# Hybrid layer of gated short convolution and causal attention with output projection

A Trainium2 kernel in Tile, and a series of changes to it. Each change is traced through the code, then its result is given.

The kernel walks 160 weight pieces in one unrolled loop: 48 "A" pieces for q, k and v, 80 "B" pieces for the attention gate and the convolution streams, and 32 "Y" pieces for the output projection. DMAs fill `raw` tiles, ScalarE and VectorE split each into a high part `wh` and a low part `wl`, and TensorE accumulates three products per piece into `acc`, which has two buffers of two PSUM banks each; the last "Y" unit accumulates in three `aux` tiles instead. All later steps (norms, transposes, one causal 256-token attention block per head, convolution, gating) are booked with `at` into numbered slots and run after that slot's matmuls, using four one-bank `aux` tiles. High and low halves of k and of the second q half live in `yh` and `yl` until the gated outputs replace them. Recorded dependencies between tile accesses order the engines, and a reused slot waits for every access to its previous tile.

## The reference

~~~python
import jax, jax.numpy as jnp
from jax import lax
import numpy as np
D_MODEL = 2048
BATCH = 1
SEQ = 256
DEPTH = 1
D_CONV = D_MODEL // 2
CONV_GROUPS = 16
CONV_WIDTH = 3
D_ATTN = D_MODEL - D_CONV
N_HEADS = 8
HEAD_DIM = D_ATTN // N_HEADS
D_MIX = D_CONV + D_ATTN
D_IN = 4 * D_CONV + 4 * D_ATTN
MOBA_BLOCK = 256
MOBA_TOPK = 3
Q_CHUNK = 64
EPS = 1e-6
kernel_name = "hymba_conv_moba_hybrid"
def rms_norm(x, gain):
    xf = x.astype(jnp.float32)
    y = xf * lax.rsqrt(jnp.mean(xf * xf, axis=-1, keepdims=True) + EPS)
    return (y * gain.astype(jnp.float32)).astype(x.dtype)
def short_gated_conv(h, b_gate, c_gate, conv_w):
    seq = h.shape[1]
    u = c_gate * h
    u_pad = jnp.pad(u, ((0, 0), (CONV_WIDTH - 1, 0), (0, 0)))
    conv = u_pad[:, 0:seq] * conv_w[0]
    for tap in range(1, CONV_WIDTH):
        conv = conv + u_pad[:, tap:tap + seq] * conv_w[tap]
    return b_gate * conv
def moba_attention(q, k, v):
    bsz, n_heads, seq, hd = q.shape
    n_blocks = -(-seq // MOBA_BLOCK)
    pad = n_blocks * MOBA_BLOCK - seq
    k_pad = jnp.pad(k, ((0, 0), (0, 0), (0, pad), (0, 0)))
    v_pad = jnp.pad(v, ((0, 0), (0, 0), (0, pad), (0, 0)))
    k_blocks = k_pad.reshape(bsz, n_heads, n_blocks, MOBA_BLOCK, hd)
    v_blocks = v_pad.reshape(bsz, n_heads, n_blocks, MOBA_BLOCK, hd)
    k_mean = jnp.mean(k_blocks.astype(jnp.float32), axis=3)
    k_sel = min(MOBA_TOPK, n_blocks)
    scale = hd ** -0.5
    n_chunks = seq // Q_CHUNK
    q_chunks = q.reshape(bsz, n_heads, n_chunks, Q_CHUNK, hd).transpose(2, 0, 1, 3, 4)
    b_idx = jnp.arange(bsz)[:, None, None]
    h_idx = jnp.arange(n_heads)[None, :, None]
    block_ids = jnp.arange(n_blocks)
    slot_ids = jnp.arange(k_sel)
    key_offsets = jnp.arange(MOBA_BLOCK)
    def chunk_fn(args):
        ci, q_blk = args
        start = ci * Q_CHUNK
        own = start // MOBA_BLOCK
        q_pos = start + jnp.arange(Q_CHUNK)
        gate = jnp.einsum('bhqd,bhnd->bhqn', q_blk.astype(jnp.float32), k_mean)
        gate = jnp.where(block_ids < own, gate, -jnp.inf)
        _, sel = lax.top_k(gate, k_sel)
        sel_valid = slot_ids < own
        k_own = lax.dynamic_index_in_dim(k_blocks, own, axis=2, keepdims=False)
        v_own = lax.dynamic_index_in_dim(v_blocks, own, axis=2, keepdims=False)
        s_own = jnp.einsum('bhqd,bhkd->bhqk', q_blk, k_own).astype(jnp.float32) * scale
        k_pos = own * MOBA_BLOCK + key_offsets
        s_own = jnp.where(k_pos[None, :] <= q_pos[:, None], s_own, -jnp.inf)
        scores = []
        for slot in range(k_sel):
            k_g = k_blocks[b_idx, h_idx, sel[..., slot]]
            s = jnp.einsum('bhqd,bhqkd->bhqk', q_blk, k_g).astype(jnp.float32) * scale
            scores.append(jnp.where(sel_valid[slot], s, -jnp.inf))
        scores.append(s_own)
        probs = jax.nn.softmax(jnp.concatenate(scores, axis=-1), axis=-1).astype(v.dtype)
        out = jnp.einsum('bhqk,bhkd->bhqd', probs[..., k_sel * MOBA_BLOCK:], v_own)
        for slot in range(k_sel):
            v_g = v_blocks[b_idx, h_idx, sel[..., slot]]
            p_slot = probs[..., slot * MOBA_BLOCK:(slot + 1) * MOBA_BLOCK]
            out = out + jnp.einsum('bhqk,bhqkd->bhqd', p_slot, v_g)
        return out.astype(q.dtype)
    outs = lax.map(chunk_fn, (jnp.arange(n_chunks), q_chunks))
    return outs.transpose(1, 2, 0, 3, 4).reshape(bsz, n_heads, seq, hd)
def setup_inputs(seed: int = 0) -> dict:
    key = jax.random.key(seed)
    ks = jax.random.split(key, 9)
    x = jax.random.normal(ks[0], (BATCH, SEQ, D_MODEL), jnp.float32)
    norm_gain = 1.0 + 0.1 * jax.random.normal(ks[1], (DEPTH, D_MODEL), jnp.float32)
    w_in = jax.random.normal(ks[2], (DEPTH, D_MODEL, D_IN), jnp.float32) * D_MODEL ** -0.5
    conv_w = jax.random.normal(ks[3], (DEPTH, CONV_WIDTH, D_CONV), jnp.float32) * CONV_WIDTH ** -0.5
    q_norm_gain = 1.0 + 0.1 * jax.random.normal(ks[4], (DEPTH, HEAD_DIM), jnp.float32)
    k_norm_gain = 1.0 + 0.1 * jax.random.normal(ks[5], (DEPTH, HEAD_DIM), jnp.float32)
    conv_out_gain = 1.0 + 0.1 * jax.random.normal(ks[6], (DEPTH, D_CONV), jnp.float32)
    attn_out_gain = 1.0 + 0.1 * jax.random.normal(ks[7], (DEPTH, D_ATTN), jnp.float32)
    w_out = jax.random.normal(ks[8], (DEPTH, D_MIX, D_MODEL), jnp.float32) * D_MIX ** -0.5
    return {"x": x, "norm_gain": norm_gain, "w_in": w_in, "conv_w": conv_w,
            "q_norm_gain": q_norm_gain, "k_norm_gain": k_norm_gain,
            "conv_out_gain": conv_out_gain, "attn_out_gain": attn_out_gain, "w_out": w_out}
def reference(x, norm_gain, w_in, conv_w, q_norm_gain, k_norm_gain, conv_out_gain, attn_out_gain, w_out):
    bsz, seq, _ = x.shape
    split_points = [D_CONV, 2 * D_CONV, 3 * D_CONV, 4 * D_CONV,
                    4 * D_CONV + D_ATTN, 4 * D_CONV + 2 * D_ATTN, 4 * D_CONV + 3 * D_ATTN]
    for layer in range(DEPTH):
        h = rms_norm(x, norm_gain[layer])
        proj = jnp.einsum('bsd,de->bse', h, w_in[layer])
        h_conv, b_gate, c_gate, z_conv, q, k, v, z_attn = jnp.split(proj, split_points, axis=-1)
        y_conv = short_gated_conv(h_conv, b_gate, c_gate, conv_w[layer])
        y_conv = rms_norm(y_conv, conv_out_gain[layer]) * jax.nn.silu(z_conv)
        q = rms_norm(q.reshape(bsz, seq, N_HEADS, HEAD_DIM), q_norm_gain[layer]).transpose(0, 2, 1, 3)
        k = rms_norm(k.reshape(bsz, seq, N_HEADS, HEAD_DIM), k_norm_gain[layer]).transpose(0, 2, 1, 3)
        v = v.reshape(bsz, seq, N_HEADS, HEAD_DIM).transpose(0, 2, 1, 3)
        y_attn = moba_attention(q, k, v).transpose(0, 2, 1, 3).reshape(bsz, seq, D_ATTN)
        y_attn = rms_norm(y_attn, attn_out_gain[layer]) * jax.nn.silu(z_attn)
        y = jnp.concatenate([y_conv, y_attn], axis=-1)
        x = x + jnp.einsum('bse,ed->bsd', y, w_out[layer])
    return x
_drawn_inputs = setup_inputs
def setup_inputs(seed=0):
    import zlib
    import numpy as np
    out = dict(_drawn_inputs(seed))
    spreads = {}
    factors = {}
    for name, (base, spread) in spreads.items():
        noise = np.random.default_rng([zlib.crc32(name.encode()), seed]).standard_normal(out[name].shape)
        drawn = base * np.exp(spread * noise) if base else spread * noise
        out[name] = __import__('jax').numpy.asarray(drawn.astype(out[name].dtype))
    for name, factor in factors.items():
        out[name] = (out[name] * factor).astype(out[name].dtype)
    return out
~~~

## The kernel

This version passes the check below.

~~~python
from contextlib import ExitStack
import numpy as np
import concourse.bass as bass
import concourse.tile as tile
from concourse import mybir
from concourse._compat import with_exitstack
from concourse.masks import make_identity
F32 = mybir.dt.float32
FR = mybir.dt.float32r
BF16 = mybir.dt.bfloat16
AF = mybir.ActivationFunctionType
OP = mybir.AluOpType
AX = mybir.AxisListType
P = 128
SEQ = 256
NT = SEQ // P
DM = 2048
KT = DM // P
DG = 1024
CW = 512
HD = 128
NH = DG // HD
HPC = CW // HD
GW = 2 * P
NG = DG // GW
GPT = GW // P
EPS = 1e-6
MASKED = -3.0e38
A_ORDER = [(name, c) for c in range(DG // CW) for name in "qkv"]
B_ORDER = [("a", g) for g in range(NG)] + [(name, g) for g in range(NG) for name in "hcbz"]
FIRST = {name: n * DG for n, name in enumerate("hbczqkva")}
G_Q, G_K, G_C, G_A, C_W = 0, 1, 2, 10, 18
NPAR = C_W + 3 * DG // P
LEAD = 3
LOADS = LEAD + 3
SINGLE = 4
NWARM = 10
SHIFT, UNSHIFTED = 16, (3, KT // 2)
@with_exitstack
def hybrid_layer(ctx: ExitStack, tc: tile.TileContext, xT, x, w_a, w_b, w_out, par, out):
    nc = tc.nc
    cst = ctx.enter_context(tc.tile_pool(name="cst", bufs=1))
    wp = ctx.enter_context(tc.tile_pool(name="wp", bufs=LEAD + 2))
    tp = ctx.enter_context(tc.tile_pool(name="tp", bufs=1))
    ps = ctx.enter_context(tc.tile_pool(name="ps", bufs=1, space=bass.MemoryType.PSUM))
    ctx.enter_context(tc.manual_schedule())
    def t2k(shape=(CW,)):
        n = int(np.prod(shape))
        t = tp.tile([P, CW + 64], F32, name="t2k", bufs=12)[:, :n]
        return t.rearrange("p (a b) -> p a b", a=shape[0]) if len(shape) > 1 else t
    def aux():
        return ps.tile([P, CW], F32, name="aux", bufs=4)
    cst.tile([P, 224], F32, name="pad_front")
    xs = cst.tile([P, KT, 2, SEQ], FR, name="xs")
    yh = cst.tile([P, KT, SEQ], FR, name="yh")
    yl = cst.tile([P, KT, SEQ], FR, name="yl")
    prm = cst.tile([P, NPAR], F32, name="prm")
    warm = cst.tile([P, P], BF16, name="warm")
    nc.vector.memset(warm, 0.0)
    a = aux()
    for i in range(NWARM):
        nc.tensor.matmul(a.rearrange("p (a b) -> p a b", b=P), warm, warm[:, None, :].to_broadcast([P, CW // P, P]),
                         start=i == 0, stop=i == NWARM - 1)
    spark = cst.tile([P, 1], F32, name="spark")
    neg_half = cst.tile([P, NT * HPC], F32, name="neg_half")
    nc.gpsimd.memset(neg_half, -0.5)
    cst.tile([P, 16], F32, name="pad_ones")
    ones = cst.tile([P, P], FR, name="ones")
    nc.vector.tensor_scalar(ones, warm, 1.0, None, op0=OP.add)
    ident = cst.tile([P, P], F32, name="ident")
    make_identity(nc, ident)
    msk = cst.tile([P, 3, P], F32, name="msk")
    nc.gpsimd.memset(msk, 0.0)
    for b in (0, 2):
        nc.gpsimd.affine_select(out=msk[:, b], in_=msk[:, b], compare_op=OP.is_ge, fill=MASKED, base=0,
                                pattern=[[-1, P]], channel_multiplier=1)
    todo = {}
    def at(slot, f, *args):
        todo.setdefault(slot, []).append((f, args))
    def then(slot, f, g, *args):
        r = f(*args)
        at(slot, g, *args, r)
    def by_parts(acc, stationary, moving, first, last):
        (sh, sl), (mh, ml) = stationary, moving
        nc.tensor.matmul(acc, sh, mh, start=first, stop=False)
        nc.tensor.matmul(acc, sh, ml, start=False, stop=False)
        nc.tensor.matmul(acc, sl, mh, start=False, stop=last)
    def rsqrt(dst, ms):
        nc.gpsimd.tensor_tensor(dst, ms, neg_half[:, :ms.shape[-1]], op=OP.pow)
    sums = {}
    def add_squares(key, src):
        sq = tp.tile([P, CW], F32, name="sq", bufs=2)
        nc.scalar.activation(sq.rearrange("p (a t) -> p a t", a=2), src, AF.Square)
        if key not in sums:
            s = sums[key] = cst.tile([P, SEQ], F32, name="sums_" + key)
            nc.vector.tensor_add(s, sq[:, :SEQ], sq[:, SEQ:])
        else:
            for i in range(2):
                nc.vector.tensor_add(sums[key], sums[key], sq[:, i * SEQ:(i + 1) * SEQ])
    def split_rows(src):
        hi, lo = (tp.tile([P, SEQ], FR, name=n, bufs=1) for n in ("row_h", "row_l"))
        nc.scalar.activation(hi, src, AF.Copy)
        nc.vector.tensor_tensor(lo, src, hi.bitcast(F32), op=OP.subtract)
        return hi, lo
    def partition_sums(hi, lo):
        a = aux()
        nc.tensor.matmul(a[:, :SEQ], ones, hi, start=True, stop=False)
        nc.tensor.matmul(a[:, :SEQ], ones, lo, start=False, stop=True)
        return a
    def by_token(dst, a):
        for t in range(NT):
            d = tp.tile([P, P], F32, name="diag", bufs=2)
            nc.vector.tensor_tensor_reduce(out=d, in0=a[:, t * P:(t + 1) * P], in1=ident, scale=1.0, scalar=0.0,
                                           op0=OP.mult, op1=OP.add, accum_out=dst[:, t:t + 1])
    def token_sums(slot, key, f):
        def summed(a):
            ms = tp.tile([P, NT], F32, name="ms_t", bufs=2)
            by_token(ms, a)
            f(ms)
        at(slot, lambda: at(slot + 2, lambda hl=split_rows(sums[key]): at(slot + 3, summed, partition_sums(*hl))))
    x_raw = {}
    def load_xT(k, n):
        if k % 2 == 0:
            x_raw[k // 2] = t2k((2, SEQ + 1))
        (nc.sync if k else nc.scalar).dma_start(x_raw[k // 2][:, k % 2:k % 2 + n], xT[:, k:k + n])
        if k == 0:
            nc.scalar.activation(spark, warm[:, :1], AF.Copy)
    def split_x(k):
        src, g = x_raw[k // 2][:, k % 2, :SEQ], x_raw[k // 2][:, k % 2, SEQ:]
        nc.scalar.activation(xs[:, k, 0], src, AF.Copy, scale=g)
        nc.vector.scalar_tensor_tensor(xs[:, k, 1], src, g, xs[:, k, 0].bitcast(F32), op0=OP.mult, op1=OP.subtract)
    rx = cst.tile([P, NT], F32, name="rx")
    rxb = cst.tile([P, SEQ], F32, name="rxb")
    rx2b = cst.tile([P, SEQ], F32, name="rx2b")
    def x_rms(ms):
        nc.vector.tensor_scalar(ms, ms, 1.0 / DM, EPS, op0=OP.mult, op1=OP.add)
        rsqrt(rx, ms)
    def x_diagonal():
        d = t2k((SEQ,))
        for t in range(NT):
            nc.vector.tensor_scalar(d[:, t * P:(t + 1) * P], ident, rx[:, t:t + 1], None, op0=OP.mult)
        return d
    def x_rowed(a):
        nc.scalar.activation(rxb, a[:, :SEQ], AF.Copy)
        nc.scalar.activation(rx2b, a[:, :SEQ], AF.Square)
    qk_0, v_sb, sq, ssq_h, r_h, qn = {}, {}, {}, {}, {}, {}
    oT = cst.tile([P, NH, SEQ], F32, name="oT")
    scale = HD ** -0.5
    def head_squares(key, t, acc):
        sq[key, t] = tp.tile([P, HPC, HD], F32, name="sq", bufs=2)
        nc.scalar.activation(sq[key, t], acc, AF.Square)
    def head_sums(key):
        ssq_h[key] = tp.tile([P, NT, HPC], F32, name="ssq", bufs=2)
        for t in range(NT):
            nc.vector.tensor_reduce(ssq_h[key][:, t], sq.pop((key, t)), axis=AX.X, op=OP.add)
    def head_rms(key):
        ssq = ssq_h[key]
        for t in range(NT):
            nc.vector.tensor_scalar(ssq[:, t], ssq[:, t], rx[:, t:t + 1], rx[:, t:t + 1], op0=OP.mult, op1=OP.mult)
        r_h[key] = tp.tile([P, NT, HPC], F32, name="r", bufs=2)
        ms = tp.tile([P, NT * HPC], F32, name="ms", bufs=2)
        nc.vector.tensor_scalar(ms, ssq.rearrange("p t h -> p (t h)"), 1.0 / HD, EPS, op0=OP.mult, op1=OP.add)
        rsqrt(r_h[key].rearrange("p t h -> p (t h)"), ms)
    def head_norm(key, t, acc):
        f = tp.tile([P, HPC], F32, name="f", bufs=2)
        nc.vector.tensor_scalar(f, r_h[key][:, t], rx[:, t:t + 1], None, op0=OP.mult)
        qn[key, t] = t2k((HPC, HD))
        nc.vector.tensor_mul(qn[key, t], acc.rearrange("p (h d) -> p h d", h=HPC),
                             f[:, :, None].to_broadcast([P, HPC, HD]))
    def head_transposes(key, t, col):
        a = aux()
        for i in range(HPC):
            nc.tensor.transpose(a[:, i * P:(i + 1) * P], qn[key, t][:, i], ident)
        return a
    def k_parts(c):
        return (y[:, c * HPC:(c + 1) * HPC] for y in (yh, yl))
    def q1_parts(c):
        n = HPC * P // SEQ
        return (y[:, KT // 2 + c * n:KT // 2 + (c + 1) * n].rearrange("p a (b t) -> p (a b) t", t=P) for y in (yh, yl))
    def head_transposed(key, t, col, a):
        (name, c), src, g = key, a.rearrange("d (h t) -> d h t", h=HPC), prm[:, col:col + 1]
        if t == 0:
            qk_0[key] = tp.tile([P, HPC, P], F32, name="qk_0", bufs=4)
            nc.scalar.activation(qk_0[key], src, AF.Copy, scale=g)
        if name == "k":
            hi, lo = (y[:, :, t * P:(t + 1) * P] for y in k_parts(c))
        elif t == 1:
            hi, lo = q1_parts(c)
        else:
            return
        nc.scalar.activation(hi, src, AF.Copy, scale=g)
        nc.vector.scalar_tensor_tensor(lo, src, g, hi.bitcast(F32), op0=OP.mult, op1=OP.subtract)
    sc, mx, pr, pT, den = {}, {}, {}, {}, {}
    def scores(h):
        c, i = divmod(h, HPC)
        a = sc[h] = aux()
        nc.tensor.matmul(a[:, :P], qk_0["q", c][:, i], qk_0["k", c][:, i], start=True, stop=True)
        by_parts(a[:, P:3 * P], [q[:, i] for q in q1_parts(c)], [k[:, i] for k in k_parts(c)], True, True)
    parts = ((0, slice(0, P)), (1, slice(P, 3 * P)))
    def mask(h):
        s = pr[h] = tp.tile([P, 3 * P], F32, name="s", bufs=3)
        mx[h] = tp.tile([P, NT], F32, name="mx", bufs=2)
        m = msk.rearrange("p b k -> p (b k)")
        for t, sl in parts:
            nc.vector.tensor_tensor_reduce(out=s[:, sl], in0=sc[h][:, sl], in1=m[:, sl], scale=-scale, scalar=3.0e38,
                                           op0=OP.add, op1=OP.min, accum_out=mx[h][:, t:t + 1])
    def exponent(h):
        p = tp.tile([P, 3 * P], F32, name="p", bufs=3)
        den[h] = tp.tile([P, NT], F32, name="den", bufs=2)
        for t, sl in parts:
            nc.scalar.activation(p[:, sl], pr[h][:, sl], AF.Exp, scale=-1.0, bias=mx[h][:, t:t + 1],
                                 accum_out=den[h][:, t:t + 1])
        pr[h] = p
    def normalize(h):
        rden = tp.tile([P, NT], F32, name="rden", bufs=2)
        nc.vector.reciprocal(rden, den[h])
        for t, sl in parts:
            nc.vector.tensor_scalar(pr[h][:, sl], pr[h][:, sl], rden[:, t:t + 1], None, op0=OP.mult)
    def p_transposes(h):
        a = pT[h] = aux()
        for b in range(3):
            nc.tensor.transpose(a[:, b * P:(b + 1) * P], pr[h][:, b * P:(b + 1) * P], ident)
    def p_transposed(h):
        a, (hi, lo) = pT[h], (tp.tile([P, SEQ], FR, name=n, bufs=2) for n in ("pTh", "pTl"))
        p1 = tp.tile([P, P], F32, name="pT1", bufs=2)
        pT[h] = hi, lo, p1
        nc.scalar.activation(hi, a[:, :SEQ], AF.Copy)
        nc.vector.tensor_tensor(lo, a[:, :SEQ], hi.bitcast(F32), op=OP.subtract)
        nc.scalar.activation(p1, a[:, SEQ:3 * P], AF.Copy)
    def attend(h):
        c, i = divmod(h, HPC)
        a = sc[h] = aux()
        vh, vl, v1 = (v[:, i * HD:(i + 1) * HD] for v in v_sb[c])
        hi, lo, p1 = pT[h]
        by_parts(a[:, :SEQ], (vh, vl), (hi, lo), True, False)
        nc.tensor.matmul(a[:, P:SEQ], v1, p1, start=False, stop=True)
    def attended(h):
        nc.scalar.activation(oT[:, h], sc[h][:, :SEQ], AF.Copy)
    def split_y(y, kt, col):
        for i in range(GPT):
            src, g = y[:, i], prm[:, col + i:col + i + 1]
            nc.scalar.activation(yh[:, kt + i], src, AF.Copy, scale=g)
            nc.vector.scalar_tensor_tensor(yl[:, kt + i], src, g, yh[:, kt + i].bitcast(F32),
                                           op0=OP.mult, op1=OP.subtract)
    r_a = cst.tile([P, NT], F32, name="r_a")
    r_c = cst.tile([P, NT], F32, name="r_c")
    cst.tile([P, 88], F32, name="pad_end")
    def a_rms(ms):
        nc.vector.tensor_scalar(ms, ms, 1.0 / DG, EPS, op0=OP.mult, op1=OP.add)
        rsqrt(r_a, ms)
    def c_rms(ms):
        nc.vector.tensor_mul(ms, ms, rx)
        nc.vector.tensor_mul(ms, ms, rx)
        nc.vector.tensor_scalar(ms, ms, 1.0 / DG, EPS, op0=OP.mult, op1=OP.add)
        rsqrt(r_c, ms)
    def c_rms2():
        nc.vector.tensor_mul(r_c, r_c, rx)
    h_sb, u_sb, cv, yc, z_sb = {}, {}, {}, {}, {}
    def by_channel(rows):
        return rows[:, None, :].to_broadcast([P, GPT, SEQ])
    def added(acc):
        d = t2k((GPT, SEQ))
        nc.scalar.activation(d, acc[:, :, SEQ:], AF.Copy)
        nc.vector.tensor_add(d, acc[:, :, :SEQ], d)
        return d
    def h_done(g, acc):
        h_sb[g] = added(acc)
    def h_scaled(g):
        nc.vector.tensor_mul(h_sb[g], h_sb[g], by_channel(rx2b))
    def c_done(g, acc):
        u_sb[g] = added(acc)
        nc.vector.tensor_mul(u_sb[g], u_sb[g], h_sb[g])
    def conv(g):
        cv[g] = t2k((GPT, SEQ))
        for i in range(GPT):
            w = [prm[:, C_W + tap * (DG // P) + g * GPT + i:][:, :1] for tap in range(3)]
            nc.scalar.activation(cv[g][:, i], u_sb[g][:, i], AF.Copy, scale=w[2])
            for s in (1, 2):
                d = cv[g][:, i, s:]
                nc.vector.scalar_tensor_tensor(d, u_sb[g][:, i, :SEQ - s], w[2 - s], d, op0=OP.mult, op1=OP.add)
    def b_done(g, acc):
        yc[g] = added(acc)
        nc.vector.tensor_mul(yc[g], yc[g], cv[g])
    def z_done(g, acc):
        z_sb[g] = added(acc)
        nc.vector.tensor_mul(z_sb[g], z_sb[g], by_channel(rxb))
    def z_silu(g):
        nc.scalar.activation(z_sb[g], z_sb[g], AF.Silu)
    def z_gate(g, o, kt, col):
        y = z_sb[g]
        nc.vector.tensor_mul(y, y, o)
        split_y(y, kt + g * GPT, col + g * GPT)
    def v_done(c, t, acc):
        r = rx[:, t:t + 1]
        if t == 0:
            hi, lo = v_sb[c] = [tp.tile([P, CW], FR, name=n, bufs=2) for n in ("vh", "vl")]
            nc.scalar.activation(hi, acc, AF.Copy, scale=r)
            nc.vector.scalar_tensor_tensor(lo, acc, r, hi.bitcast(F32), op0=OP.mult, op1=OP.subtract)
        else:
            v_sb[c].append(tp.tile([P, CW], F32, name="v1", bufs=2))
            nc.scalar.activation(v_sb[c][2], acc, AF.Copy, scale=r)
    def finish_a(name, c, acc, e):
        key, col = (name, c), G_Q if name == "q" else G_K
        late = X_RMS if (name, c) == A_ORDER[0] else 0
        for t in range(NT):
            if name == "v":
                at(e + 1, v_done, c, t, acc[:, t])
            else:
                at(e + 1, head_squares, key, t, acc[:, t])
                at(max(e + 4 + t, late + 2 ), head_norm, key, t, acc[:, t])
                at(max(e + 6, late + 4) + t, then, max(e + 7, late + 5) + t, head_transposes, head_transposed, key, t, col)
        if name != "v":
            at(e + 2, head_sums, key)
            at(max(e + 2, late + 1), head_rms, key)
            return
        for i in range(HPC):
            h, b = c * HPC + i, e + 2 + 2 * i
            for d, f in enumerate((scores, mask, exponent, normalize, p_transposes, p_transposed, attend, attended)):
                at(b + d, f, h)
    def finish_b(name, g, acc, e):
        if name == "a":
            at(e + 1, z_done, g, acc)
            at(e + 2, z_silu, g)
            at(A_DONE + 2 * g, lambda: z_gate(g, oT[:, g * GPT:(g + 1) * GPT], KT // 2, G_A))
        elif name == "h":
            at(e + 1, h_done, g, acc)
            at(e + 2, h_scaled, g)
        elif name == "c":
            at(e + 1, c_done, g, acc)
            at(e + 2, conv, g)
        elif name == "b":
            at(e + 1, b_done, g, acc)
            at(e + 2, lambda: add_squares("c", yc[g]))
        else:
            at(e + 1, z_done, g, acc)
            at(e + 2, z_silu, g)
            at(e + 3, lambda: z_gate(g, yc[g], 0, G_C))
    units = [("A", n, w_a[n], KT) for n in range(len(A_ORDER))] + [("B", n, w_b[n], KT) for n in range(len(B_ORDER))]
    units += [("Y", (n, k), w_out[n, :, k:k + KT // 2], KT // 2) for k in (KT // 2, 0) for n in range(DM // CW)]
    pieces = []
    for kind, n, w, kts in units:
        pk, cols = (4, GW) if kind == "B" else (2, CW)
        pieces += [(kind, n, w[:, k:k + pk], k, k + pk == kts, pk, cols) for k in range(0, kts, pk)]
    raws, ws = {}, {}
    def load(j):
        if j >= len(pieces):
            return
        _, _, src, _, _, pk, cols = pieces[j]
        raw = raws[j] = wp.tile([P, pk, cols], F32, name="raw", bufs=LEAD)
        if j < SINGLE:
            for i in range(2):
                if j == 0 or i == 0:
                    load_xT(2 * j + i, 1 if j == 0 else 2)
                nc.sync.dma_start(raw[:, i:i + 1], src[:, i:i + 1])
            return
        if j == SINGLE:
            nc.sync.dma_start(prm, par)
        if j < KT // 2:
            load_xT(2 * j, 2)
        nc.sync.dma_start(raw, src)
    def split(j):
        if j >= len(pieces):
            return
        raw = raws.pop(j)
        kind, n, _, k, _, pk, _ = pieces[j]
        shift = SHIFT if kind == "B" and (n, k) != UNSHIFTED else 0
        wh, wl = (wp.tile([P, 2 * CW + 64], FR, name=m)[:, o:o + 2 * CW].rearrange("p (k c) -> p k c", k=pk)
                  for m, o in (("wh", shift), ("wl", 0)))
        ws[j] = (wh, wl)
        if j < SINGLE:
            for i in range(2):
                if j + i == 0:
                    nc.vector.tensor_copy(wh[:, i], raw[:, i])
                else:
                    nc.scalar.activation(wh[:, i], raw[:, i], AF.Copy)
                nc.vector.tensor_tensor(wl[:, i], raw[:, i], wh[:, i].bitcast(F32), op=OP.subtract)
                split_x(2 * j + i)
            return
        if j < KT // 2:
            for i in range(2):
                split_x(2 * j + i)
        nc.scalar.activation(wh, raw, AF.Copy)
        nc.vector.tensor_tensor(wl, raw, wh.bitcast(F32), op=OP.subtract)
    def by_chan(acc, k, w, i, first, last):
        for b in range(GPT):
            wh, wl = (a[:, i, b * P:(b + 1) * P] for a in w)
            nc.tensor.matmul(acc[:, b], wh, xs[:, k].rearrange("p s t -> p (s t)"), start=first, stop=False)
            nc.tensor.matmul(acc[:, b, :SEQ], wl, xs[:, k, 0], start=False, stop=last)
    res = {}
    def load_res(n):
        for t in range(NT):
            r = res[n, t] = t2k()
            nc.sync.dma_start(r, x[t * P:(t + 1) * P, n * CW:(n + 1) * CW])
    def gather(n, t, acc, r, cols=slice(0, CW)):
        d = res[n, t][:, cols]
        nc.vector.scalar_tensor_tensor(d, acc, r[:, t:t + 1], d, op0=OP.mult, op1=OP.add)
    def store(n, t, eng, cols=slice(0, CW)):
        eng.dma_start(out[t * P:(t + 1) * P, n * CW + cols.start:n * CW + cols.stop], res[n, t][:, cols])
    ends = {}
    for j, (kind, n, _, _, last, _, _) in enumerate(pieces):
        if last:
            ends[kind, n] = j
    for j in range(KT // 2):
        at(j + 1, lambda j=j: add_squares("x", x_raw[j][:, :, :SEQ]))
    X_RMS = KT // 2 + 4
    token_sums(X_RMS - 3, "x", x_rms)
    e1 = ends["A", 2]
    at(e1, lambda: at(e1 + 1, lambda hl=split_rows(x_diagonal()): at(e1 + 2, x_rowed, partition_sums(*hl))))
    A_DONE = max(ends["A", len(A_ORDER) - 1] + 18, ends["B", NG - 1] + 3)
    for g in range(NG):
        at(ends["A", len(A_ORDER) - 1] + 12 + 2 * g, lambda g=g: add_squares("a", oT[:, g * GPT:(g + 1) * GPT]))
    e = ends["B", len(B_ORDER) - 2]
    token_sums(e, "a", a_rms)
    token_sums(e + 3, "c", c_rms)
    at(e + 7, c_rms2)
    for j in range(LOADS):
        load(j)
    for j in range(LEAD):
        split(j)
    acc = None
    for j, (kind, n, _, k, last, pk, _) in enumerate(pieces):
        load(j + LOADS)
        split(j + LEAD)
        if k == 0:
            acc = ps.tile([P, 2, CW], F32, name="acc", bufs=2)
        w = ws.pop(j)
        if kind == "B":
            for i in range(pk):
                by_chan(acc, k + i, w, i, k + i == 0, last and i == pk - 1)
            if last:
                finish_b(*B_ORDER[n], acc, j)
        elif kind == "A":
            for i in range(pk):
                if j < SINGLE:
                    for n, (s, m) in enumerate(((0, 0), (0, 1), (1, 0))):
                        for t in range(NT):
                            nc.tensor.matmul(acc[:, t], xs[:, k + i, s, t * P:(t + 1) * P], w[m][:, i],
                                             start=k + i == 0 and n == 0, stop=False)
                    continue
                for t in range(NT):
                    tok = slice(t * P, (t + 1) * P)
                    by_parts(acc[:, t], [xs[:, k + i, s, tok] for s in range(2)], [a[:, i] for a in w], k + i == 0,
                             last and i == pk - 1)
            if last:
                finish_a(*A_ORDER[n], acc, j)
        else:
            n, k0 = n
            tail = k0 == 0 and n == DM // CW - 1
            if tail and k == 0:
                acc = {(t, c): aux() for t in range(NT) for c in range(1 + t)}
            if k0 and k == 0:
                at(j, load_res, n)
            if not tail:
                order = [(i, t, slice(0, CW), acc[:, t]) for i in range(pk) for t in range(NT)]
            else:
                order = [(i, t, slice(c * CW // (1 + t), (c + 1) * CW // (1 + t)), acc[t, c][:, :CW // (1 + t)])
                         for t, c in acc for i in range(pk)]
            for i, t, c, ac in order:
                tok = slice(t * P, (t + 1) * P)
                by_parts(ac, [y[:, k0 + k + i, tok] for y in (yh, yl)], [a[:, i, c] for a in w], k + i == 0,
                         last and i == pk - 1)
                if tail and last and i == pk - 1:
                    gather(n, t, ac, r_c, c)
                    store(n, t, nc.sync, c)
            if last and not tail:
                for t in range(NT):
                    at(j + 1, gather, n, t, acc[:, t], r_a if k0 else r_c)
                    if not k0:
                        at(j + 1, store, n, t, nc.gpsimd)
        for f, args in todo.pop(j, ()):
            f(*args)
    assert not todo, sorted(todo)
def kernel(**inputs):
    import concourse.bacc as bacc
    from concourse.bass_utils import run_bass_kernel_spmd
    a = {n: np.asarray(v) for n, v in inputs.items()}
    x = np.ascontiguousarray(a["x"][0])
    def columns(w, firsts, width):
        w = w.reshape(KT, P, -1)
        return np.ascontiguousarray(np.stack([w[:, :, f:f + width].transpose(1, 0, 2) for f in firsts]))
    def by_partition(v):
        return v.reshape(-1, P).T
    par = np.ascontiguousarray(np.concatenate(
        [by_partition(a[n][0]) for n in ("q_norm_gain", "k_norm_gain", "conv_out_gain", "attn_out_gain")]
        + [by_partition(a["conv_w"][0, tap]) for tap in range(3)], axis=1))
    arrays = {
        "xT": np.ascontiguousarray(np.concatenate([x.reshape(SEQ, KT, P).transpose(2, 1, 0),
                                                   by_partition(a["norm_gain"][0])[:, :, None]], axis=2)),
        "x": x,
        "w_a": columns(a["w_in"][0], [FIRST[name] + c * CW for name, c in A_ORDER], CW),
        "w_b": columns(a["w_in"][0], [FIRST[name] + g * GW for name, g in B_ORDER], GW),
        "w_out": columns(a["w_out"][0], range(0, DM, CW), CW),
        "par": par,
    }
    nc = bacc.Bacc("TRN2", target_bir_lowering=False, num_devices=1)
    args = [nc.dram_tensor(f"in_{n}_dram", v.shape, mybir.dt.from_np(v.dtype), kind="ExternalInput").ap()
            for n, v in arrays.items()]
    o = nc.dram_tensor("out_dram", (SEQ, DM), F32, kind="ExternalOutput").ap()
    with tile.TileContext(nc) as tc:
        hybrid_layer(tc, *args, o)
    r = run_bass_kernel_spmd(nc, [{f"in_{n}_dram": v for n, v in arrays.items()}], core_ids=[0])
    return r.results[0]["out_dram"].reshape(1, SEQ, DM)
~~~

## The check

Each version is built for the chip and then run in the instruction-level simulator with its race detector on. The run must end, and the outputs must be finite and agree with the reference within bounds. A version can fail by a data race (a PSUM bank conflict among them), a semaphore race, a deadlock, NaN or inf, wrong values, a read of memory that it has not written, or a refusal by the build. The simulator fills memory that was never written with NaN and refuses most reads of bytes that still belong to an earlier tile. Tile gives a tile its slot at its first write; tiles of one tag take their slots in the order in which the code first writes them, while other ready work may be reordered; a deadlock over slots is found when the kernel is built.

## Change 1, to the kernel above

~~~diff
--- before.py
+++ after.py
@@ -193,9 +193,12 @@
     sc, mx, pr, pT, den = {}, {}, {}, {}, {}
     def scores(h):
         c, i = divmod(h, HPC)
-        a = sc[h] = aux()
-        nc.tensor.matmul(a[:, :P], qk_0["q", c][:, i], qk_0["k", c][:, i], start=True, stop=True)
-        by_parts(a[:, P:3 * P], [q[:, i] for q in q1_parts(c)], [k[:, i] for k in k_parts(c)], True, True)
+        for d in range(2):
+            a = sc[h + d] = aux()
+            nc.tensor.matmul(a[:, :P], qk_0["q", c][:, i + d], qk_0["k", c][:, i + d], start=True, stop=True)
+        for d in range(2):
+            by_parts(sc[h + d][:, P:3 * P], [q[:, i + d] for q in q1_parts(c)], [k[:, i + d] for k in k_parts(c)], True,
+                     True)
     parts = ((0, slice(0, P)), (1, slice(P, 3 * P)))
     def mask(h):
         s = pr[h] = tp.tile([P, 3 * P], F32, name="s", bufs=3)
@@ -229,11 +232,15 @@
         nc.scalar.activation(p1, a[:, SEQ:3 * P], AF.Copy)
     def attend(h):
         c, i = divmod(h, HPC)
-        a = sc[h] = aux()
-        vh, vl, v1 = (v[:, i * HD:(i + 1) * HD] for v in v_sb[c])
-        hi, lo, p1 = pT[h]
-        by_parts(a[:, :SEQ], (vh, vl), (hi, lo), True, False)
-        nc.tensor.matmul(a[:, P:SEQ], v1, p1, start=False, stop=True)
+        for whole in (False, True):
+            for d in range(2):
+                vh, vl, v1 = (v[:, (i + d) * HD:(i + d + 1) * HD] for v in v_sb[c])
+                hi, lo, p1 = pT[h + d]
+                if not whole:
+                    sc[h + d] = aux()
+                    by_parts(sc[h + d][:, :SEQ], (vh, vl), (hi, lo), True, False)
+                else:
+                    nc.tensor.matmul(sc[h + d][:, P:SEQ], v1, p1, start=False, stop=True)
     def attended(h):
         nc.scalar.activation(oT[:, h], sc[h][:, :SEQ], AF.Copy)
     def split_y(y, kt, col):
@@ -308,15 +315,17 @@
             else:
                 at(e + 1, head_squares, key, t, acc[:, t])
                 at(max(e + 4 + t, late + 2 ), head_norm, key, t, acc[:, t])
-                at(max(e + 6, late + 4) + t, then, max(e + 7, late + 5) + t, head_transposes, head_transposed, key, t, col)
+                at(max(e + 7, late + 5), then, max(e + 8, late + 6), head_transposes, head_transposed, key, t, col)
         if name != "v":
             at(e + 2, head_sums, key)
             at(max(e + 2, late + 1), head_rms, key)
             return
-        for i in range(HPC):
+        for i in range(0, HPC, 2):
             h, b = c * HPC + i, e + 2 + 2 * i
             for d, f in enumerate((scores, mask, exponent, normalize, p_transposes, p_transposed, attend, attended)):
                 at(b + d, f, h)
+                if f not in (scores, attend):
+                    at(b + d, f, h + 1)
     def finish_b(name, g, acc, e):
         if name == "a":
             at(e + 1, z_done, g, acc)
~~~

The change makes `scores` and `attend` handle two heads per call, books the other head steps in pairs, and books both halves of `head_transposes` in one slot. Two things are to be checked: whether the four `aux` buffers suffice for all tiles live at once, and whether `qk_0`, `yh` and `yl` hold both halves of q and k before `scores` reads them.

`aux` has four one-bank buffers. For c = 0, `e` is 23: `scores(0)` writes two tiles in slot 25 beside the `x_rowed` tile, and `mask` reads the two in slot 26. Slot 29 runs `p_transposes` for heads 0 and 1 and `scores(2)`, four tiles, all read in slot 30. `attend(0)` in 31, `p_transposes` in 33 and `attend(2)` in 35 take two each, read one slot later. Transposes of q and k take two each in slots 17, 22, 38 and 46, outside 25–36 and 49–60. Four is the peak, and it fits. The two-slot tags `mx`, `den`, `rden`, `pTh`, `pTl` and `pT1` each hold one pair, whose readers are booked before the next pair's writes four slots later.

Each head in `attend` owns a bank. The PSUM page of the Trainium skill says a starting matmul clears bits only in its own bank, so the other head's start leaves the later `start=False` product adding correctly.

Both halves pass `head_transposed` in slots 18 (q) and 23 (k) for c = 0, and 39 and 47 for c = 1. `scores` starts in 25 and 49. `z_gate` overwrites `yh` and `yl` only from slot 66, so every operand is complete.

Verdict: it passes the check.

Result: the version passed the check.

## Change 2, to the kernel above

~~~diff
--- before.py
+++ after.py
@@ -32,7 +32,6 @@
 G_Q, G_K, G_C, G_A, C_W = 0, 1, 2, 10, 18
 NPAR = C_W + 3 * DG // P
 LEAD = 3
-LOADS = LEAD + 3
 SINGLE = 4
 NWARM = 10
 SHIFT, UNSHIFTED = 16, (3, KT // 2)
@@ -50,7 +49,7 @@
         return t.rearrange("p (a b) -> p a b", a=shape[0]) if len(shape) > 1 else t
     def aux():
         return ps.tile([P, CW], F32, name="aux", bufs=4)
-    cst.tile([P, 224], F32, name="pad_front")
+    cst.tile([P, 32], F32, name="pad_front")
     xs = cst.tile([P, KT, 2, SEQ], FR, name="xs")
     yh = cst.tile([P, KT, SEQ], FR, name="yh")
     yl = cst.tile([P, KT, SEQ], FR, name="yl")
@@ -122,6 +121,8 @@
     def load_xT(k, n):
         if k % 2 == 0:
             x_raw[k // 2] = t2k((2, SEQ + 1))
+            if k > 2:
+                nc.vector.memset(x_raw[k // 2][:, 0, :1], 0.0)
         (nc.sync if k else nc.scalar).dma_start(x_raw[k // 2][:, k % 2:k % 2 + n], xT[:, k:k + n])
         if k == 0:
             nc.scalar.activation(spark, warm[:, :1], AF.Copy)
@@ -346,7 +347,7 @@
         if j >= len(pieces):
             return
         _, _, src, _, _, pk, cols = pieces[j]
-        raw = raws[j] = wp.tile([P, pk, cols], F32, name="raw", bufs=LEAD)
+        raw = raws[j] = wp.tile([P, pk, cols], F32, name="raw", bufs=LEAD + 1)
         if j < SINGLE:
             for i in range(2):
                 if j == 0 or i == 0:
@@ -375,12 +376,16 @@
                     nc.scalar.activation(wh[:, i], raw[:, i], AF.Copy)
                 nc.vector.tensor_tensor(wl[:, i], raw[:, i], wh[:, i].bitcast(F32), op=OP.subtract)
                 split_x(2 * j + i)
+                if j + i == 0:
+                    load(2)
+            load(j + LEAD)
             return
         if j < KT // 2:
             for i in range(2):
                 split_x(2 * j + i)
         nc.scalar.activation(wh, raw, AF.Copy)
         nc.vector.tensor_tensor(wl, raw, wh.bitcast(F32), op=OP.subtract)
+        load(j + LEAD)
     def by_chan(acc, k, w, i, first, last):
         for b in range(GPT):
             wh, wl = (a[:, i, b * P:(b + 1) * P] for a in w)
@@ -413,13 +418,12 @@
     token_sums(e, "a", a_rms)
     token_sums(e + 3, "c", c_rms)
     at(e + 7, c_rms2)
-    for j in range(LOADS):
+    for j in range(2):
         load(j)
     for j in range(LEAD):
         split(j)
     acc = None
     for j, (kind, n, _, k, last, pk, _) in enumerate(pieces):
-        load(j + LOADS)
         split(j + LEAD)
         if k == 0:
             acc = ps.tile([P, 2, CW], F32, name="acc", bufs=2)
~~~

The change issues loads from inside `split`, adds a `raw` slot, shrinks `pad_front`, and puts a one-column `memset` before the DMA into `x_raw` for later pairs. Two things are to be checked: whether every piece and its `x_raw` columns are loaded exactly once and before `split` reads them, and whether the enlarged `wp` fits in SBUF beside `cst` and `tp`.

`for j in range(2)` loads pieces 0 and 1, `split(0)` calls `load(2)` after its first `split_x`, and every `split(j)` ends with `load(j + LEAD)`. Pieces 3 to 159 therefore come from `split(0)` to `split(156)`, and later calls return at `if j >= len(pieces)`. Each piece is loaded once, from piece 3 on inside `split(j - 3)` and pieces 0 to 2 before `split(1)`; with four `raw` slots, piece j+3 reuses the slot of piece j-1, which `split` has already read.

`load(j)` for j < 8 also fills `x_raw[j]`: two one-row DMAs for j = 0, one two-row DMA otherwise. The `memset` touches one column of pairs 2 to 7, and the DMA after it rewrites that column. `split` and `add_squares` wait on that DMA, so they read `xT`.

`pad_front` falls from 896 to 128 bytes, leaving `cst` at 82,560. `wp` with four `raw` slots is 59,904 and `tp` is 70,144. The sum is 212,608 bytes, 207.625 KiB, inside the 224 − 16 = 208 KiB that the SBUF page of the Trainium skill gives. The pools fit.

Verdict: it passes the check.

Result: the version passed the check.

## Change 3, on top of change 2

~~~diff
--- before.py
+++ after.py
@@ -121,8 +121,6 @@
     def load_xT(k, n):
         if k % 2 == 0:
             x_raw[k // 2] = t2k((2, SEQ + 1))
-            if k > 2:
-                nc.vector.memset(x_raw[k // 2][:, 0, :1], 0.0)
         (nc.sync if k else nc.scalar).dma_start(x_raw[k // 2][:, k % 2:k % 2 + n], xT[:, k:k + n])
         if k == 0:
             nc.scalar.activation(spark, warm[:, :1], AF.Copy)
@@ -347,7 +345,7 @@
         if j >= len(pieces):
             return
         _, _, src, _, _, pk, cols = pieces[j]
-        raw = raws[j] = wp.tile([P, pk, cols], F32, name="raw", bufs=LEAD + 1)
+        raw = raws[j] = wp.tile([P, pk, cols], F32, name="raw", bufs=LEAD)
         if j < SINGLE:
             for i in range(2):
                 if j == 0 or i == 0:
~~~

The change removes the `memset` that precedes the DMA into later `x_raw` tiles and returns the tag `raw` to `LEAD` slots. Two things are to be checked: whether `load(j + LEAD)` takes a `raw` slot only after `split(j)` has finished reading it, and whether the DMAs alone write every `x_raw` element that `split_x` and `add_squares` read.

`split(j)` reads `raw` in its copies to `wh` and its subtractions into `wl`, and calls `load(j + LEAD)` as its last statement. With three slots, pieces 0, 1 and 2 take fresh ones; piece 3 follows piece 0, and piece j+3 follows piece j. All readers of piece j are already issued when the new DMA is, and the slot is released only after them. Those readers wait for the `raw` DMAs of piece j, which stand earlier on the sync queue, and for `wh` and `wl` slots last used by piece j−5, whose matmuls were issued two steps before. No circle forms.

`x_raw[j]` is a view of 2 x 257 columns. `load(0)` writes its two rows by two DMAs, and `load(1)` to `load(7)` write both rows by one, each row being 256 tokens plus the gain column of `xT`. `split_x` reads columns `:SEQ` and `SEQ:`, and `add_squares` reads `:SEQ`. Every element read is written by a DMA, so the `memset` supplied no value that survived.

Verdict: it passes the check.

Result: the version passed the check.

## Change 4, on top of change 2

~~~diff
--- before.py
+++ after.py
@@ -121,8 +121,6 @@
     def load_xT(k, n):
         if k % 2 == 0:
             x_raw[k // 2] = t2k((2, SEQ + 1))
-            if k > 2:
-                nc.vector.memset(x_raw[k // 2][:, 0, :1], 0.0)
         (nc.sync if k else nc.scalar).dma_start(x_raw[k // 2][:, k % 2:k % 2 + n], xT[:, k:k + n])
         if k == 0:
             nc.scalar.activation(spark, warm[:, :1], AF.Copy)
~~~

The change removes the one-column `memset` on later `x_raw` tiles, so that the DMA in `load_xT` becomes their first write; `raw` keeps `LEAD + 1` slots. Two things are to be checked: whether the DMA covers every column of `x_raw` that is read later, and whether the `t2k` slots are assigned without overlap or deadlock when that DMA is the first write.

`x_raw[j]` is a 2 x 257 view of a `t2k` tile. `load(0)` sends its two rows as two DMAs; `load(1)` to `load(7)` send both rows at once from `xT[:, k:k + n]`, which holds 256 tokens and the gain per row. `split_x` reads `:SEQ` and `SEQ:`, and `add_squares` reads `:SEQ`. All 514 columns of the view are written by DMA, and columns 514 to 575 of the tile are never read.

`t2k` has 12 slots. The eight `x_raw` tiles are its first tiles, written in order of `load(0)` to `load(7)`, so each DMA opens a slot that no earlier tile used and waits for no release. The two `qn` tiles of ("q", 0) in slot 14 and the two of ("k", 0) in 19 and 20 make twelve.

The thirteenth tile is the one in `x_diagonal`, slot 23. The last reader of any `x_raw` tile is `add_squares` in slot 8, so released slots exist by then. No tile overlaps a live one and no wait closes on itself.

Verdict: it passes the check.

Result: the version passed the check.
